# A change to a kernel

A Trainium2 kernel in raw Bass. Each change is traced through the code before it is run; then its result is given, and at the end why.

## The inputs

From the reference program:

~~~python
D_MODEL = 1024
BATCH = 1
SEQ = 256
DEPTH = 1
MOBA_HEAD_DIM = 64
MOBA_HEADS = (D_MODEL // 2) // MOBA_HEAD_DIM
MOBA_WIDTH = MOBA_HEADS * MOBA_HEAD_DIM
MOBA_BLOCK = 256
MOBA_TOPK = 3
Q_BLOCK = 128
GLA_HEADS = 4
GLA_VAL_DIM = (D_MODEL // 2) // GLA_HEADS
GLA_KEY_DIM = GLA_VAL_DIM // 2
GLA_VWIDTH = GLA_HEADS * GLA_VAL_DIM
GLA_KWIDTH = GLA_HEADS * GLA_KEY_DIM
GLA_GATE_RANK = 16
GLA_GATE_TAU = 16.0
GLA_CHUNK = 64
MIX_WIDTH = MOBA_WIDTH + GLA_VWIDTH
IN_COLS = 3 * MOBA_WIDTH + 2 * GLA_KWIDTH + 2 * GLA_VWIDTH + GLA_GATE_RANK
D_FF = 256 * ((8 * D_MODEL // 3 + 255) // 256)
CONV_WIDTH = 3
ROPE_THETA = 10000.0
EPS = 1e-6
MIX_WIDTH_2 = 256
CONV_K = 3
GMLP_GROUPS = 4
GMLP_CHUNK = 128
HEAD_DIM = 64
SB_HEADS = MIX_WIDTH_2 // HEAD_DIM
FOX_HEADS = MIX_WIDTH_2 // HEAD_DIM
N_BRANCH = 4
FFN_HIDDEN = -(-8 * D_MODEL // (3 * 256)) * 256
N_IN = sum(IN_SPLIT_SIZES)
_drawn_inputs = setup_inputs
def setup_inputs(seed=0):
    out = dict(first_inputs(seed))
    for name, value in second_inputs(seed + 1).items():
        if name != "x":
            out[name + "_2"] = value
    return out
def setup_inputs(seed=0):
    import zlib
    import numpy as np
    out = dict(_drawn_inputs(seed))
    spreads = {}
    factors = {'gla_norm_g': 4.744,
     'ffn_norm_g': 3.013,
     'conv_b': 3.082,
     'gmlp_ln_g_2': 5.066,
     'gmlp_ln_b_2': 22.05,
     'fox_q_norm_g_2': 7.994,
     'fox_k_norm_g_2': 8.0,
     'b_spatial_2': 2.783,
     'norm_ffn_g_2': 2.798}
    for name, (base, spread) in spreads.items():
        noise = np.random.default_rng([zlib.crc32(name.encode()), seed]).standard_normal(out[name].shape)
        drawn = base * np.exp(spread * noise) if base else spread * noise
        out[name] = __import__('jax').numpy.asarray(drawn.astype(out[name].dtype))
    for name, factor in factors.items():
        out[name] = (out[name] * factor).astype(out[name].dtype)
    return out
~~~

## The kernel

This version passes the check below. Parts that the changes do not touch are left out, as marked.

~~~python
from contextlib import ExitStack
import numpy as np
import concourse.bass as bass
from concourse import mybir
ALU = mybir.AluOpType
ACT = mybir.ActivationFunctionType
F32 = mybir.dt.float32
F32R = mybir.dt.float32r
AX_X = mybir.AxisListType.X
P = 128
T = 256
TT = T // P
D = 1024
KT = D // P
EPS = 1e-6
NEG = -1e30
HD = 64
SCALE = HD ** -0.5
MOBA_W = 512
MOBA_H = MOBA_W // HD
GLA_H, GLA_K, GLA_V = 4, 64, 128
GLA_KW, GLA_VW, GATE_RANK, GATE_TAU = GLA_H * GLA_K, GLA_H * GLA_V, 16, 16.0
D_FF = 2816
MIX2 = 256
FOX_H = 4
N_BRANCH = 4
SLAB_W = 256
SLAB = KT * SLAB_W
FF = D_FF // SLAB_W
# ... lines 30 to 36 stand in the diff
EARLY = [f"e{n}_{m}" for n in range(2) for m in range(4)]
FFN_ORDER = (["g0", "v0"] + [n for f in range(1, FF - 2) for n in (f"g{f}", f"v{f}", f"d{f - 1}")]
             + [f"{x}{f}" for f in (FF - 2, FF - 1) for x in "gv"] + [f"d{f}" for f in range(FF - 3, FF)])
WARM = 12
TILED = {1: [("ffn1", "g0")], 3: [("ffn2", "g0")]}
FFN_PAIRS = (FF - 3) // 2 - 1
MERGE = [x for m in range(4) for x in ([f"l2_{m}", f"l3_{m}", f"m{m}"] + ([f"o{m - 1}"] if m else []))] + ["o3"]
STREAM = ([("in1", n) for n in IN1] + [("out1", n) for n in OUT1] + [("ffn1", n) for n in FFN_ORDER]
          + [("in2", n) for n in IN2] + [("in2", n) for n in EARLY]
          + [("mix2", n) for n in MERGE] + [("ffn2", n) for n in FFN_ORDER])
NS = len(STREAM)
AT = {key: i for i, key in enumerate(STREAM)}
GLA_LEVELS = [0, 128, 64, 32, 16, 8, 4, 2, 1]
LEVEL_SLAB = {n: max(2, i + 1) for i, n in enumerate(GLA_LEVELS)}
MASKED_LEVELS = [n for n in GLA_LEVELS if n != 128]
LATER_ALONE = 8
C_ID, C_EPS, C_MHALF = 0, 128, 129
C_FIRST = 132
C_NEG, C_ROT, C_COS, C_SIN = (C_FIRST + n for n in (0, 128, 256, 512))
C_LEV = C_FIRST + 768
# ... lines 57 to 63 left out
V_LAY = {}
# ... lines 65 to 74 left out
def build(nc, x_in, slabs_in, vec_in, cst_in, out):
    with ExitStack() as ctx:
# ... lines 77 to 80 left out
        raw = sb("raw", [P, RAW, SLAB])
        hiw = sb("hiw", [P, SPLIT, SLAB], F32R)
        low = sb("low", [P, SPLIT, SLAB], F32R)
        xx = sb("xx", [P, KT, 2, T], F32R)
        xhi, xlo = xx[:, :, 0, :], xx[:, :, 1, :]
        yhi = sb("yhi", [P, KT, T], F32R)
        ylo = sb("ylo", [P, KT, T], F32R)
        h = sb("h", [P, TT, D])
# ... lines 89 to 128 left out
        def s(name):
            if name not in S:
                S[name] = sem(name)
            return S[name]
        raw_full = [sem(f"raw_full{i}") for i in range(RAW)]
        hi_made = sem("hi_made")
        lo_made = sem("lo_made")
# ... lines 136 to 158 left out
        def tenant(name, bank, gives_back=1):
# ... lines 160 to 162 left out
        def bank(name):
            return ps[:, lease[name][0], :]
        def full(name):
            return bank_full[lease[name][0]], lease[name][1]
        def fills(name):
            return bank_full[lease[name][0]], 1
        def frees(name):
            return bank_free[lease[name][0]], 1
        def given_back(name):
            b, _, before, gives_back = lease[name]
            return bank_free[b], before + gives_back
# ... lines 174 to 176 left out
        def take_bank(pe, name):
            b, _, n, _ = lease[name]
            if n:
                pe.wait_ge(bank_free[b], n)
# ... lines 181 to 184 left out
        for i, n in enumerate(IN1):
# ... lines 186 to 202 left out
        for tt in range(TT):
# ... lines 204 to 232 left out
        for i, n in enumerate(EARLY):
# ... lines 234 to 246 left out
        for tt in range(TT):
# ... lines 248 to 255 left out
        def hidden_full(k, f, j, i=None):
            b, use, per_pair = hidden_at(k, f, j)
            n = ffn_lease[k][b][0] + use + 1
            return bank_full[4 + b], n if i is None else n + i * per_pair
        def hidden_free(k, f, j, i=None, done=True):
            b, use, per_pair = hidden_at(k, f, j)
            n = ffn_lease[k][b][1] + (use + done) * FREE[k]
            return bank_free[4 + b], n if i is None else n + i * per_pair * FREE[k]
        def ffn_splits(k, f):
            b = AT[(k, "g0")]
            if f == 0:
                return [b + 3], [], [b + 4], []
            if f == FF - 1:
                return [], [], [b + 3 * FF - 1], [b + 3 * FF] if b + 3 * FF < NS else []
            n = b + 5 + 3 * (f - 1)
            return [n], [n + 1], [n + 2], []
        down_used = {"ffn1": sem("down_used1"), "ffn2": sem("down_used2")}
        proj_used = {"out1": sem("proj_used1"), "mix2": sem("proj_used2")}
        def consumed(n, i=None):
            stage, name = STREAM[n]
# ... lines 276 to 281 stand in the diff
                    return down_used[stage], f + 1 if i is None else f + 1 + 2 * i
                return hidden_full(stage, f, "gv".index(name[0]), i)
            if stage == "out1":
                return proj_used[stage], OUT1.index(name) + 1
            if stage == "mix2" and name[0] == "o":
                return proj_used[stage], int(name[1:]) + 1
            if stage == "mix2" and name[0] == "m":
                return full(f"br{name[1:]}_3")
            if name in EARLY or stage == "mix2":
                return full(f"{name}_1")
            return full(name)
        def piece(at, *shape):
            n = int(np.prod(shape))
            assert at + n <= arena_w, (at, shape)
            v = arena[:, at:at + n]
            if len(shape) == 1:
                return v
            names = "abcd"[:len(shape)]
            return v.rearrange(f"p ({' '.join(names)}) -> p {' '.join(names)}", **dict(zip(names, shape)))
        fg2, junk_two = piece(10240, D), piece(11264, D // 2)
        squared = piece(2048, TT, 2, D // 2)
        junk_whole = piece(2560, D)
        gains, gain = piece(12288, KT, P), st[:, 0:KT]
        hn = [piece(at, TT, D) for at in (12288, 0, 12288, 12288)]
        rows_of = {1: [piece(7680, TT, 256)], 3: [piece(7680, TT, 256)]}
# ... lines 307 to 311 left out
        gv = piece(6912, TT, 2, 256)
        grT = piece(7936, GLA_H, T)
        Adiag = piece(8960, 2, 4, P)
        Aoff = piece(9984, 2, 2, P)
        qpre, mrot = [piece(10496, 2, T), piece(14592, 2, T)], piece(11008, 2, T)
# ... lines 317 to 319 left out
        mv = piece(13568, TT, 2, 256)
# ... lines 321 to 336 left out
        sv = piece(8192, TT, 256)
        fqp, fkp = piece(5632, FOX_H, T), piece(9216, FOX_H, T)
        fv = piece(10240, TT, 256)
        fz = piece(10752, T)
        uT, vt = piece(11264, 2, T), piece(11776, TT, 256)
        vn = piece(12288, TT, 256)
# ... lines 343 to 360 left out
            return full(f"mo{hh // 2}" if hh < 8 else f"fo{(hh - 8) // 2}")
        def column_half(t, c):
            return t.rearrange("p (k c) -> p k c", k=KT)[:, :, c * P:(c + 1) * P]
        def level_halves(t, i):
            L = GLA_LEVELS[1 + i]
            v = t.rearrange("p a b -> p (a b)").rearrange("p (n l) -> p n l", n=2 * T // (2 * L))
            return v[:, :, 0:L], v[:, :, L:2 * L]
        def halves(ap):
            return ap.rearrange("p (a b) -> p a b", b=128)[:, 0:3:2, :]
        block = ctx.enter_context(nc.Block())
        @block.sync
        def _(sp):
            for tt in range(TT):
                sp.dma_start(h[:, tt, :], x_in[tt * P:(tt + 1) * P, :]).then_inc(s(f"x{tt}_in"), 16)
            sp.dma_start(cst[:, 0:C_FIRST], cst_in[:, 0:C_FIRST]).then_inc(s("cst_first_in"), 16)
            sp.dma_start(vec[:, 0:V_FIRST], vec_in[:, 0:V_FIRST]).then_inc(s("vec_first_in"), 16)
            sp.dma_start(raw[:, 0, :], slabs_in[0]).then_inc(raw_full[0], 16)
            for j in range(1, RAW):
                sp.dma_start(raw[:, j, :], slabs_in[j]).then_inc(raw_full[j], 16)
# ... lines 380 to 386 stand in the diff
                    rope_i = ROPED.index(IN1[n - 5])
                    sp.wait_ge(*given_back(IN1[n - 5]))
                    if rope_i >= 2:
                        sp.wait_ge(s("roped"), rope_i - 1)
                    for b in range(4):
                        sp.dma_start(qswap[rope_i % 2][32 * (b ^ 1):32 * (b ^ 1) + 32], qpre[rope_i % 2][32 * b:32 * b + 32])\
                          .then_inc(s(f"swapped{rope_i}"), 16)
            with sp.Fori(4, NS // RAW) as i:
                for j in range(RAW):
                    sp.wait_ge(lo_made, i * RAW + (j + 1 - RAW))
                    sp.dma_start(raw[:, j, :], slabs_in[i * RAW + j]).then_inc(raw_full[j], 16)
            for n in range(NS // RAW * RAW, NS):
                sp.wait_ge(lo_made, n - RAW + 1)
                sp.dma_start(raw[:, n % RAW, :], slabs_in[n]).then_inc(raw_full[n % RAW], 16)
            sp.wait_ge(s("h_made"), 14)
            sp.dma_start(out[0:P, :], h[:, 0, :]).then_inc(s("out_sent"), 16)
            sp.wait_ge(s("h_made"), 15)
            sp.dma_start(out[P:T, 0:D // 2], h[:, 1, 0:D // 2]).then_inc(s("out_sent"), 16)
            sp.wait_ge(s("h_made"), 16)
            sp.dma_start(out[P:T, D // 2:], h[:, 1, D // 2:]).then_inc(s("out_sent"), 16)
            sp.wait_ge(s("out_sent"), 16 * (TT + 1))
        @block.gpsimd
        def _(pool):
# ... lines 410 to 417 left out
            def residual_roots():
                for tt in range(TT):
# ... lines 420 to 434 left out
            pool.wait_ge(*given_back("gk"))
            pool.wait_ge(s("gates_summed"), 1)
            for i, L in enumerate(GLA_LEVELS[1:]):
# ... lines 438 to 447 left out
            for tt in range(TT):
# ... lines 449 to 456 left out
            for tt in range(TT):
# ... lines 458 to 460 left out
            for j, dst in enumerate((fqp, fkp)):
# ... lines 462 to 466 left out
            for tt in range(TT):
                inverse_roots(3, tt)
        @block.scalar
        def _(act):
            me = Chain("act_step")
            def rnd(n, i=None):
                act.wait_ge(raw_full[n % RAW], 16 * (n // RAW + 1) if i is None else 16 * (n // RAW + 1) + i * 32)
                if n >= SPLIT:
                    act.wait_ge(*consumed(n - SPLIT, i))
                act.activation(hiw[:, n % SPLIT, :], raw[:, n % RAW, :], ACT.Copy).then_inc(hi_made, 1)
# ... lines 477 to 493 left out
            def first_turned():
                for kt in range(KT):
                    act.wait_ge(*full(f"n0_{kt // 2}"))
                    act.activation(xhi[:, kt, :], bank(f"n0_{kt // 2}")[:, kt % 2 * T:(kt % 2 + 1) * T], ACT.Copy,
# ... lines 498 to 506 left out
            def tile_turned(n, tt):
                for kt in range(KT):
# ... lines 509 to 511 left out
                    act.activation(xhi[:, kt, tt * P:(tt + 1) * P], bank(name)[:, k * P:(k + 1) * P], ACT.Copy,
# ... lines 513 to 517 left out
            def evacuate(name, dst, func=ACT.Copy, scale=1.0):
                act.wait_ge(*full(name))
                src = bank(name)
                if len(dst.shape) == 3:
                    src = src.rearrange("p (a b) -> p a b", a=dst.shape[1])
                return act.activation(dst, src, func, scale=scale).then_inc(*frees(name))
# ... lines 524 to 531 left out
            act.wait_ge(raw_full[0], 16)
            for c in range(2):
                act.activation(column_half(hiw[:, 0, :], c), column_half(raw[:, 0, :], c), ACT.Copy)\
# ... lines 535 to 539 left out
            evacuate("gq", gqT, scale=SCALE)
# ... lines 541 to 549 left out
            evacuate("gk", gkT)
# ... lines 551 to 566 left out
                act.activation(pex[hh % 2][:, 128:384], bank(f"{pre}{hh % 8}")[:, 128:384], ACT.Exp, scale=SCALE,
                               bias=st[:, c + 1:c + 2], accum_out=st[:, c + 3:c + 4])\
                   .then_inc(*frees(f"{pre}{hh % 8}"))
            def turned_name(hh):
                return f"mt{hh}" if hh < 8 else f"ft{hh - 8}"
            def turned_probs(hh, pt):
                name = turned_name(hh)
                act.wait_ge(*full(name))
                if hh % 8 >= 2:
                    act.wait_ge(*pv_done(hh - 2))
                act.activation(pt[hh % 2], bank(name)[:, 0:384], ACT.Copy).then_inc(*frees(name))
            def head_out(name, chunk):
                act.wait_ge(*full(name))
                act.activation(yhi[:, chunk, :], bank(name)[:, 0:T], ACT.Copy).then_inc(s("head_hi"), 1)
            def gla_norm(j):
                act.wait_ge(*full(f"gs{j}"))
                act.activation(orr[j], bank(f"gs{j}").rearrange("p (a b) -> p a b", a=2), ACT.Ln,
                               scale=1.0 / GLA_V, bias=eps).then_inc(*frees(f"gs{j}"))
                act.wait_ge(*given_back(f"gs{j}"))
                act.activation(orr[j], orr[j], ACT.Exp, scale=-0.5).then_inc(s("o_rstd"), 1)
# ... lines 587 to 594 stand in the diff
            decay(1)
            for k in range(2, 12):
                name = IN1[k]
                if name in ROPED:
# ... lines 599 to 605 stand in the diff
                        act.activation(osq[j], bank(f"go{j}").rearrange("p (a b) -> p a b", a=2),
                                       ACT.Square).then_inc(s("o_sq"), 1)
                        evacuate(f"go{j}", og[j])
                if k < 11:
                    rnd(k + 3)
                if k == 2:
                    diag01()
                if 2 <= k <= 7:
                    decay(k)
                if k == 11:
                    for j in range(2):
                        gla_norm(j)
                if k >= 6:
                    turned_probs(k - 6, pt1)
                if k >= 5:
                    softmax_head(k - 5, "ms", pex1)
                if k in (8, 10):
                    head_out(f"mo{(k - 8) // 2}", (k - 8) // 2)
            act.wait_ge(*given_back("gr1"))
            tables("silu_and_others")
            act.activation(grT, grT, ACT.Silu).then_inc(s("silu_gates"), 1)
# ... lines 627 to 636 left out
            first_ffn = AT[("ffn1", "g0")]
# ... lines 638 to 640 left out
            for tt in range(TT):
# ... lines 642 to 732 left out
            b2 = AT[("in2", IN2[0])]
# ... lines 734 to 762 left out
            def fox_norms():
                for j, n in enumerate(("fqs", "fks")):
# ... lines 765 to 775 left out
            for k in range(19):
                if k < 11 and IN2[k] in ("sq", "sk", "sv", "fv", "cc", "u", "v"):
                    evacuate(IN2[k], {"sq": sqT, "sk": skT, "sv": sv, "fv": fv, "cc": cc, "u": uT, "v": vt}[IN2[k]])
# ... lines 779 to 807 left out
                if k == 15:
# ... lines 809 to 811 left out
                    for tt in range(TT):
# ... lines 813 to 815 left out
            base = AT[("mix2", "l2_0")]
# ... lines 817 to 823 left out
            for m in range(4):
# ... lines 825 to 828 left out
                for j in range(2):
                    rnd_to(AT[("mix2", f"l{2 + j}_{m}")] + 3)
# ... lines 831 to 833 left out
                rnd_to(AT[("mix2", f"m{m}")] + 3)
# ... lines 835 to 838 left out
                if m:
                    rnd_to(AT[("mix2", f"o{m - 1}")] + 3)
            rnd_to(AT[("ffn2", "g0")] + 1)
            square(3, 0, 0)
            for tt in range(TT):
# ... lines 844 to 846 left out
            rnd_to(AT[("ffn2", "g0")] + 2)
# ... lines 848 to 850 left out
        def _(dve):
            me = Chain("dve_step")
            def res(n, i=None):
                dve.wait_ge(hi_made, n + 1 if i is None else n + 1 + 6 * i)
                dve.tensor_tensor(low[:, n % SPLIT, :], raw[:, n % RAW, :], hiw[:, n % SPLIT, :].bitcast(F32),
                                  ALU.subtract).then_inc(lo_made, 1)
            def first_rows():
                dve.wait_ge(s("x1_in"), 16)
                half = h[:, 1, D // 2:]
                dve.tensor_tensor_reduce(junk_dve, half, half, 1.0 / D, EPS, ALU.mult, ALU.add,
                                         stat(0, 2)).then_inc(s("ssq1_made"), 1)
                for tt in range(TT):
                    dve.wait_ge(s("rstd_made"), tt + 1)
                    for nh in range(2):
                        cols = slice(nh * 512, (nh + 1) * 512)
                        dve.tensor_scalar(hn[0][:, tt, cols], h[:, tt, cols], norm_scale(0, tt), None, ALU.mult)\
                           .then_inc(s("rows_scaled"), 1)
            def first_turned():
                for kt in range(KT):
                    dve.wait_ge(s("xhi_made"), (kt | 1) + 1)
                    dve.scalar_tensor_tensor(
                        out=xlo[:, kt, :], in0=bank(f"n0_{kt // 2}")[:, kt % 2 * T:(kt % 2 + 1) * T],
                        scalar=V("ng0")[:, kt:kt + 1], in1=xhi[:, kt, :].bitcast(F32), op0=ALU.mult,
# ... lines 874 to 879 left out
            def half_sum(n):
                dve.wait_ge(s("h_made"), 4 * (n - 1) + 2)
                dve.wait_ge(s("eps_added"), 1 if n == 1 else 2)
                half = h[:, 0, D // 2:]
                dve.tensor_tensor_reduce(junk_dve, half, half, 1.0 / D, stat(n, 2), ALU.mult, ALU.add,
# ... lines 885 to 906 left out
            def tile_turned(n, tt, kts):
                for kt in kts:
# ... lines 909 to 911 left out
                    t_ = slice(tt * P, (tt + 1) * P)
                    dve.scalar_tensor_tensor(
                        out=xlo[:, kt, t_], in0=bank(name)[:, k * P:(k + 1) * P],
                        scalar=V(f"ng{n}")[:, kt:kt + 1], in1=xhi[:, kt, t_].bitcast(F32), op0=ALU.mult,
# ... lines 916 to 948 left out
            for (dst, src), (hi, _) in zip(small_parts(sml), small_parts(smh)):
                dve.tensor_tensor(dst, src, hi.bitcast(F32), ALU.subtract).then_inc(s("small_lo"), 1)
            first_turned()
            dve.wait_ge(s("half_hi"), 1)
            dve.tensor_tensor(column_half(low[:, 0, :], 0), column_half(raw[:, 0, :], 0),
                              column_half(hiw[:, 0, :], 0).bitcast(F32), ALU.subtract).then_inc(s("half_lo"), 1)
            dve.wait_ge(hi_made, 1)
            dve.tensor_tensor(column_half(low[:, 0, :], 1), column_half(raw[:, 0, :], 1),
                              column_half(hiw[:, 0, :], 1).bitcast(F32), ALU.subtract).then_inc(lo_made, 1)
# ... lines 958 to 970 left out
            def level_scores(L):
                n = MASKED_LEVELS.index(L)
# ... lines 973 to 990 left out
            def rope(i, name, dst):
                dve.wait_ge(*given_back(name))
                me.step(dve, dve.tensor_tensor(dst, qpre[i % 2], C(C_COS, T).unsqueeze(1).broadcast_to([P, 2, T]), ALU.mult))
# ... lines 994 to 1024 left out
            def gla_gated(j):
                dve.wait_ge(s("silu_gates"), 1)
                for c in range(2):
                    hh = 2 * j + c
                    ins = dve.scalar_tensor_tensor(out=orr[j][:, c, :], in0=orr[j][:, c, :],
                                                   scalar=V("glag")[:, hh:hh + 1], in1=grT[:, hh, :], op0=ALU.mult,
# ... lines 1031 to 1036 left out
            for k in range(1, 12):
# ... lines 1038 to 1046 left out
                for i, n in enumerate(ROPED):
                    if IN1.index(n) + 1 == k:
# ... lines 1049 to 1072 left out
            first_ffn = AT[("ffn1", "g0")]
# ... lines 1074 to 1190 left out
            b2 = AT[("in2", IN2[0])]
            weighted_norm((down_used["ffn1"], FF), b2 + 1)
            res(b2 + 2)
            for tt in range(TT):
# ... lines 1195 to 1219 left out
            def fox_normed(j):
# ... lines 1221 to 1223 left out
                for par in range(2):
                    r = slice(64 * par, 64 * par + 64)
# ... lines 1226 to 1248 left out
            def layer_norm_sums():
                dve.wait_ge(s("v_gelu"), 2)
                me.step(dve, dve.tensor_scalar(st[:, 28:30], st[:, 42:44], -1.0 / MIX2, None, ALU.mult))
                for tt in range(TT):
                    ins = dve.tensor_scalar(vn[:, tt, :], vt[:, tt, :], st[:, 28 + tt:29 + tt], None, ALU.add)
                me.step(dve, ins)
                for tt in range(TT):
# ... lines 1256 to 1258 left out
            def layer_norm():
                dve.wait_ge(s("v_rstd"), 1)
                for tt in range(TT):
# ... lines 1262 to 1329 left out
            for m in range(4):
                for j in range(2):
                    for c in range(2):
                        gate_sum(f"l{2 + j}_{m}", c, sgl[m % 2][:, j, c * T:(c + 1) * T])
                    res_to(AT[("mix2", f"l{2 + j}_{m}")] + 3)
                for n in range(N_BRANCH):
                    if n == N_BRANCH - 1:
                        res_to(AT[("mix2", f"m{m}")] + 2)
# ... lines 1338 to 1358 left out
                res_to(AT[("mix2", f"m{m}")] + 3)
                if m:
                    res_to(AT[("mix2", f"o{m - 1}")] + (3 if m < 3 else 2))
            norm(3, (proj_used["mix2"], 4))
            res_to(AT[("ffn2", "g0")] + 2)
# ... lines 1364 to 1367 left out
        def _(pe):
# ... lines 1369 to 1371 left out
            def first_turn():
                for q in range(4):
                    take_bank(pe, f"n0_{q}")
                keep_clock("n0_3", WARM)
                pe.wait_ge(s("cst_first_in"), 16)
                for tt in range(TT):
                    for kt in range(KT):
# ... lines 1379 to 1382 left out
                        if tt == TT - 1 and kt % 2:
                            mm.then_inc(*fills(f"n0_{kt // 2}"))
            def turn_tile(n, tt):
                for kt in range(KT):
                    name, k = turned_at(n, tt, kt)
                    if k == 0:
                        take_bank(pe, name)
# ... lines 1390 to 1392 left out
                    if kt == KT - 1 or turned_at(n, tt, kt + 1)[1] == 0:
                        mm.then_inc(*fills(name))
            def tile_slab(norm, i, tt, middle=None):
                name, n = f"rows{norm}_{i}_{tt}", AT[TILED[norm][i]]
                hi, lo = slab_views(n, KT)
                t_ = slice(tt * P, (tt + 1) * P)
                take_bank(pe, name)
                o = bank(name)[:, 0:256]
                pe.wait_ge(lo_made, n + 1)
                for kt in range(KT):
                    if kt % 2 == 0:
                        pe.wait_ge(s("xhi_made"), KT + 16 * (norm - 1) + 8 * tt + kt + 2)
                    pe.matmul(o, xhi[:, kt, t_], hi[:, kt, :], start=kt == 0, stop=False)
                    pe.matmul(o, xhi[:, kt, t_], lo[:, kt, :], start=False, stop=False)
                if middle is not None:
                    middle()
                for kt in range(KT):
# ... lines 1410 to 1412 left out
                    mm = pe.matmul(o, xlo[:, kt, t_], hi[:, kt, :], start=False, stop=kt == KT - 1)
                mm.then_inc(*fills(name))
            def turn_back(norm, i, o):
                for tt in range(TT):
                    pe.wait_ge(*given_back(f"rows{norm}_{i}_{tt}"))
                for tt in range(TT):
# ... lines 1419 to 1425 left out
            def three(o, whi, wlo, mhi, mlo, start, stop):
                pe.matmul(o, whi, mhi, start=start, stop=False)
                pe.matmul(o, whi, mlo, start=False, stop=False)
                return pe.matmul(o, wlo, mhi, start=False, stop=stop)
            def slab_views(n, rows):
                return [t[:, n % SPLIT, :].rearrange("p (k c) -> p k c", k=rows) for t in (hiw, low)]
            def feature_major(o, n, norm=None):
                hi, lo = slab_views(n, KT)
                for c in range(2):
                    for kt in range(KT):
                        turned(norm if c == 0 else None, kt)
                        cc_ = slice(c * P, (c + 1) * P)
                        mm = three(o[:, c * T:(c + 1) * T], hi[:, kt, cc_], lo[:, kt, cc_], xhi[:, kt, :],
                                   xlo[:, kt, :], kt == 0, kt == KT - 1)
                return mm
            def feature_major_wide(banks, n, low_made, middle=None):
                hi, lo = slab_views(n, KT)
                for c in range(2):
                    cc_ = slice(c * P, (c + 1) * P)
                    for kt in range(KT):
                        pe.matmul(banks[:, c, :], hi[:, kt, cc_], xx[:, kt].rearrange("p a b -> p (a b)"),
# ... lines 1447 to 1450 left out
                for c in range(2):
                    cc_ = slice(c * P, (c + 1) * P)
                    for kt in range(KT):
                        mm = pe.matmul(banks[:, c, 0:T], lo[:, kt, cc_], xhi[:, kt, :], start=False, stop=kt == KT - 1)
                return mm
            def gate_slab(stage, name):
                n = AT[(stage, name)]
                hi, lo = slab_views(n, KT)
                pe.wait_ge(lo_made, n + 1)
                for c in range(2):
                    take_bank(pe, f"{name}_{c}")
                    o, cc_ = bank(f"{name}_{c}"), slice(c * P, (c + 1) * P)
                    for kt in range(KT):
                        pe.matmul(o, hi[:, kt, cc_], xx[:, kt].rearrange("p a b -> p (a b)"), start=kt == 0, stop=False)
                    for kt in range(KT):
                        mm = pe.matmul(o[:, 0:T], lo[:, kt, cc_], xhi[:, kt, :], start=False, stop=kt == KT - 1)
                    mm.then_inc(*fills(f"{name}_{c}"))
            def value_tile(name, tt, parts, last=True):
                n = AT[("in2", name)]
                hi, lo = slab_views(n, KT)
                t_ = slice(tt * P, (tt + 1) * P)
                o = bank(name)[:, tt * 256:(tt + 1) * 256]
                mm = None
                for part in parts:
                    if part == "high":
                        pe.wait_ge(hi_made, n + 1)
                    elif part in ("both", "low"):
                        pe.wait_ge(lo_made, n + 1)
                    for kt in range(KT):
                        stop = last and part == parts[-1] and kt == KT - 1
                        if part in ("high", "both"):
                            if kt % 2 == 0:
                                pe.wait_ge(s("xhi_made"), KT + 16 + 8 * tt + kt + 2)
                            mm = pe.matmul(o, xhi[:, kt, t_], hi[:, kt, :], start=kt == 0, stop=False)
                        if part in ("low", "both"):
                            mm = pe.matmul(o, xhi[:, kt, t_], lo[:, kt, :], start=False, stop=stop)
                        if part == "second":
# ... lines 1488 to 1490 left out
                            mm = pe.matmul(o, xlo[:, kt, t_], hi[:, kt, :], start=False, stop=stop)
                return mm
            def feature_major_late(o, n):
                hi, lo = slab_views(n, KT)
                for c in range(2):
                    for kt in range(KT):
                        for m in (xhi, xlo):
                            pe.matmul(o[:, c * T:(c + 1) * T], hi[:, kt, c * P:(c + 1) * P], m[:, kt, :],
                                      start=c == 0 and kt == 0 and m is xhi, stop=False)
                pe.wait_ge(lo_made, n + 1)
                for c in range(2):
                    for kt in range(KT):
                        mm = pe.matmul(o[:, c * T:(c + 1) * T], lo[:, kt, c * P:(c + 1) * P], xhi[:, kt, :], start=False,
                                       stop=c == 1 and kt == KT - 1)
                return mm
            def feature_half(o, n, c):
                hi, lo = slab_views(n, KT)
                cc_ = slice(c * P, (c + 1) * P)
                for kt in range(KT):
                    mm = three(o[:, c * T:(c + 1) * T], hi[:, kt, cc_], lo[:, kt, cc_], xhi[:, kt, :], xlo[:, kt, :],
                               kt == 0, kt == KT - 1)
                return mm
            def token_major(o, n, middle=None):
                hi, lo = slab_views(n, KT)
                for tt in range(TT):
                    if tt and middle is not None:
                        middle()
                    for kt in range(KT):
                        t_ = slice(tt * P, (tt + 1) * P)
# ... lines 1520 to 1525 stand in the diff
                pe.wait_ge(lo_made, n + 1)
                ins = how(bank(name), n) if norm is None else how(bank(name), n, norm)
                ins.then_inc(*fills(name))
            def small_product(name, cols, norm=None):
                take_bank(pe, name)
                pe.wait_ge(s("small_lo"), 2)
                for kt in range(KT):
                    turned(norm, kt)
                    mm = three(bank(name)[:, 0:T], smh[:, kt, cols], sml[:, kt, cols], xhi[:, kt, :], xlo[:, kt, :],
                               kt == 0, kt == KT - 1)
                mm.then_inc(*fills(name))
            def out_quarter(n, q, chunks, yh, yl, acc, first, last):
                hi, lo = slab_views(n, 2)
                tt, nh = q // 2, q % 2
                for j in range(2):
                    mm = three(acc, yh[:, chunks[j], tt * P:(tt + 1) * P], yl[:, chunks[j], tt * P:(tt + 1) * P],
                               hi[:, j, nh * 512:(nh + 1) * 512], lo[:, j, nh * 512:(nh + 1) * 512],
                               first and j == 0, last and j == 1)
                if last and q < 3:
                    mm.then_inc(s("quarter_out"), 1)
                return mm
            def out_slab(n, chunks, yh, yl, accs, first, last, middle=None):
                for q in range(4):
                    if q in (1, 2) and middle is not None:
                        middle[q - 1]()
                    mm = out_quarter(n, q, chunks, yh, yl, accs[q], first, last)
# ... lines 1552 to 1554 left out
            small_product("gg", slice(0, 128), 0)
            take_bank(pe, "gq")
            keep_clock("gq", 2)
            pe.wait_ge(s("half_lo"), 1)
            feature_half(bank("gq"), AT[("in1", "gq")], 0)
            pe.wait_ge(lo_made, 1)
            feature_half(bank("gq"), AT[("in1", "gq")], 1).then_inc(*fills("gq"))
            take_bank(pe, "z")
# ... lines 1563 to 1567 left out
            mm.then_inc(*fills("z"))
            project("in1", "gk", feature_major)
            def level(L):
                if L:
                    i = GLA_LEVELS.index(L) - 1
                    pe.wait_ge(s("level_scaled"), i + 1)
                    q_ = k_ = Dl[i % 2]
                else:
                    pe.wait_ge(*given_back("gq"))
                    pe.wait_ge(*given_back("gk"))
                    q_, k_ = gqT, gkT
                for par in range(2):
                    take_bank(pe, f"lev{L}_{par}")
                last = [None, None]
                for c in range(2):
                    for blk in range(1 if L == 128 else 2):
                        for par in range(2):
                            o, r = bank(f"lev{L}_{par}"), slice(64 * par, 64 * par + 64)
                            b = slice(blk * P, (blk + 1) * P)
# ... lines 1587 to 1592 left out
                for par in range(2):
                    last[par].then_inc(*fills(f"lev{L}_{par}"))
            pe.wait_ge(s("cst_rest_in"), 16)
            def softmax_scores(p):
                pair = [(bank(f"ms{i}"), slice(64 * (i % 2), 64 * (i % 2) + 64)) for i in (2 * p, 2 * p + 1)]
                for i in (2 * p, 2 * p + 1):
                    take_bank(pe, f"ms{i}")
                pe.wait_ge(s("roped"), 2 if p < 2 else 4)
                for o, r in pair:
                    pe.matmul(o[:, 0:P], qT[r, p, 0:P], kT[r, p, 0:P], start=True, stop=True)
                for i, (o, r) in enumerate(pair):
                    pe.matmul(o[:, P:3 * P], qT[r, p, P:T], kT[r, p, :], start=True, stop=True)\
                      .then_inc(*fills(f"ms{2 * p + i}"))
            def turn_probs(hh, name, pex):
                take_bank(pe, name)
# ... lines 1608 to 1610 left out
                mm.then_inc(*fills(name))
            def values(name, heads):
                take_bank(pe, name)
                for par, (pt, v0, v1) in enumerate(heads):
                    pe.matmul(bank(name)[64 * par:64 * par + 64, 0:T], v0, pt[:, 0:T], start=True, stop=False)
                for par, (pt, v0, v1) in enumerate(heads):
                    mm = pe.matmul(bank(name)[64 * par:64 * par + 64, P:T], v1, pt[:, T:T + P], start=False, stop=True)
                mm.then_inc(*fills(name))
            def moba_values(p):
                for i in (2 * p, 2 * p + 1):
                    pe.wait_ge(*given_back(f"mt{i}"))
                cols = [slice((i % 4) * HD, (i % 4 + 1) * HD) for i in (2 * p, 2 * p + 1)]
                values(f"mo{p}", [(pt1[j], mv[:, 0, p // 2, cols[j]], mv[:, 1, p // 2, cols[j]]) for j in range(2)])
            def gla_values(hh):
                name, o = f"go{hh // 2}", hh % 2 * T
                if hh % 2 == 0:
                    take_bank(pe, name)
                cols = slice((hh % 2) * GLA_V, (hh % 2 + 1) * GLA_V)
                par, c = hh % 2, hh // 2
                pe.matmul(bank(name)[:, o:o + P], gv[:, 0, hh // 2, cols], Adiag[:, par, 2 * c, :], start=True, stop=True)
                pe.matmul(bank(name)[:, o + P:o + T], gv[:, 0, hh // 2, cols], Aoff[:, par, c, :], start=True, stop=False)
                mm = pe.matmul(bank(name)[:, o + P:o + T], gv[:, 1, hh // 2, cols], Adiag[:, par, 2 * c + 1, :],
                               start=False, stop=True)
                if hh % 2:
                    mm.then_inc(*fills(name))
            def gla_sums(j):
                take_bank(pe, f"gs{j}")
                pe.wait_ge(s("o_sq"), j + 1)
                pe.matmul(bank(f"gs{j}"), ones, osq[j].rearrange("p a b -> p (a b)"), start=True, stop=True)\
# ... lines 1640 to 1651 stand in the diff
                    for j in range(2):
                        gla_sums(j)
                if k >= 5 and k % 2:
                    softmax_scores((k - 5) // 2)
                for L in levels_after.get(k, []):
                    level(L)
# ... lines 1658 to 1664 stand in the diff
                k, s_ = int(n[1:]), AT[("out1", n)]
                if c == 0:
                    for q in range(4):
                        take_bank(pe, f"w1_{q}")
                if k < 2:
                    pe.wait_ge(*given_back(f"mo{2 * k + 1}"))
                else:
                    pe.wait_ge(s("gy_lo"), k - 1)
                pe.wait_ge(lo_made, s_ + 1)
                out_slab(s_, (2 * k, 2 * k + 1), yhi, ylo, [bank(f"w1_{q}") for q in range(4)], c == 0,
                         c == len(OUT1) - 1, middle)\
# ... lines 1676 to 1682 stand in the diff
            out_1(3)
            def ffn_up(k, f, i=None, parts=2):
                n = AT[(k, f"g{f}")]
                for j in range(parts):
                    pe.wait_ge(*hidden_free(k, f, j, i, done=False))
                    halves_made = n + j + 1 if i is None else n + j + 1 + 6 * i
                    pe.wait_ge(hi_made, halves_made)
                    up_made = feature_major_wide(wide_hidden(j), n + j, (lo_made, halves_made))
                    up_made.then_inc(hidden_full(k, f, j)[0], 1)
            def last_up():
                n = AT[("ffn1", f"v{FF - 1}")]
                pe.wait_ge(*hidden_free("ffn1", FF - 1, 1, done=False))
                pe.wait_ge(lo_made, n + 1)
                hi, lo = slab_views(n, KT)
                for c in range(2):
                    cc_ = slice(c * P, (c + 1) * P)
                    for kt in range(KT):
                        mm = three(last_hidden(c), hi[:, kt, cc_], lo[:, kt, cc_], xhi[:, kt, :], xlo[:, kt, :], kt == 0,
                                   kt == KT - 1)
                mm.then_inc(hidden_full("ffn1", FF - 1, 1)[0], 1)
            def ffn_up_first(k):
                norm, n = {"ffn1": 1, "ffn2": 3}[k], AT[(k, "v0")]
# ... lines 1705 to 1712 left out
                feature_major_wide(wide_hidden(1), n, (lo_made, n + 1), back).then_inc(hidden_full(k, 0, 1)[0], 1)
            def ffn_down(k, f, i=None):
                n = AT[(k, f"d{f}")]
                if f == 0:
                    for q in range(4):
                        take_bank(pe, f"{k}_acc{q}")
                pe.wait_ge(s(f"g_lo_{k}"), f + 1 if i is None else f + 1 + 2 * i)
                pe.wait_ge(lo_made, n + 1 if i is None else n + 1 + 6 * i)
# ... lines 1721 to 1746 left out
            def ffn_down_last_two(k):
                for tt in range(TT):
                    for f in (FF - 2, FF - 1):
                        n, par = AT[(k, f"d{f}")], f % 2
                        pe.wait_ge(s(f"g_lo_{k}"), f + 1)
                        pe.wait_ge(lo_made, n + 1)
# ... lines 1753 to 1760 left out
            def stick_scores(p):
                pair = [(bank(f"ss{i}"), slice(64 * (i % 2), 64 * (i % 2) + 64)) for i in (2 * p, 2 * p + 1)]
                for i in (2 * p, 2 * p + 1):
                    take_bank(pe, f"ss{i}")
                pe.wait_ge(*given_back("sk"))
                for o, r in pair:
                    pe.matmul(o[:, 0:T], skT[r, p, 0:P], sqT[r, p, :], start=True, stop=True)
                for i, (o, r) in enumerate(pair):
                    pe.matmul(o[:, T:T + P], skT[r, p, P:T], sqT[r, p, P:T], start=True, stop=True)\
                      .then_inc(*fills(f"ss{2 * p + i}"))
            def stick_sums(i):
                name = f"sr{i}"
                take_bank(pe, name)
                pe.wait_ge(s("stick_soft"), i + 1)
                pe.matmul(bank(name)[:, 0:3 * P], C(C_SUF), Lt[i % 2], start=True, stop=False)
                pe.matmul(bank(name)[:, P:2 * P], ones, Lt[i % 2][:, 2 * P:3 * P], start=False, stop=True)\
                  .then_inc(*fills(name))
            def stick_values(p):
                pe.wait_ge(s("stick_w"), 2 * p + 2)
                cols = [slice(i * HD, (i + 1) * HD) for i in (2 * p, 2 * p + 1)]
                values(f"so{p}", [(wt[j], sv[:, 0, cols[j]], sv[:, 1, cols[j]]) for j in range(2)])
            def fox_scores(i):
                name = f"fs{i}"
                take_bank(pe, name)
# ... lines 1785 to 1789 left out
                mm.then_inc(*fills(name))
            def fox_values(p):
                for i in (2 * p, 2 * p + 1):
                    pe.wait_ge(*given_back(f"ft{i}"))
                cols = [slice(i * HD, (i + 1) * HD) for i in (2 * p, 2 * p + 1)]
                values(f"fo{p}", [(pt2[j], fv[:, 0, cols[j]], fv[:, 1, cols[j]]) for j in range(2)])
            def fox_norm(j):
                name = ("fqs", "fks")[j]
                take_bank(pe, name)
                pe.wait_ge(s("f_sq"), j + 1)
                pe.matmul(bank(name), C(C_HEAD), fsq[j].rearrange("p a b -> p (a b)"), start=True, stop=True)\
                  .then_inc(*fills(name))
            def spatial_gate():
                take_bank(pe, "gm")
                pe.wait_ge(s("v_normed"), 1)
                wsp = V("wsp").rearrange("p (a b) -> p a b", a=4)
                for g in range(4):
                    r = slice(64 * (g % 2), 64 * (g % 2) + 64)
# ... lines 1808 to 1811 left out
                mm.then_inc(*fills("gm"))
            for k, name in enumerate(IN2 + EARLY):
                how = token_major if name == "fv" else feature_major
                if k == 0:
                    take_bank(pe, "v")
                    value_tile("v", 0, ("both", "second"))
                    take_bank(pe, "sv")
# ... lines 1819 to 1821 left out
                    value_tile("sv", 0, ("low",))
                    value_tile("v", 1, ("second",)).then_inc(*fills("v"))
                elif k == 1:
                    value_tile("sv", 1, ("both", "second")).then_inc(*fills("sv"))
                elif name in EARLY:
                    gate_slab("in2", name)
                else:
                    project("in2", name, how)
                if k == 3:
                    small_product("f", slice(16, 144))
# ... lines 1832 to 1850 left out
            def mix_out(m):
                n = AT[("mix2", f"o{m}")]
                if m == 0:
                    for q in range(4):
                        take_bank(pe, f"w2_{q}")
                pe.wait_ge(s("merged_lo"), m + 1)
                pe.wait_ge(lo_made, n + 1)
# ... lines 1858 to 1860 left out
            for m in range(4):
                for j in range(2):
                    gate_slab("mix2", f"l{2 + j}_{m}")
                n_ = AT[("mix2", f"m{m}")]
                pe.wait_ge(lo_made, n_ + 1)
# ... lines 1866 to 1869 left out
                hi, lo = [t[:, n_ % SPLIT, :].rearrange("p (n k c) -> p n k c", n=4, k=2) for t in (hiw, low)]
                for n in range(N_BRANCH):
                    take_bank(pe, f"br{m}_{n}")
                    for c in range(2):
                        for k in range(2):
                            c_ = slice(c * P, (c + 1) * P)
                            mm = three(bank(f"br{m}_{n}")[:, c * T:(c + 1) * T], hi[:, n, k, c_], lo[:, n, k, c_],
                                       yhi[:, 2 * n + k, :], ylo[:, 2 * n + k, :], k == 0, k == 1)
                    mm.then_inc(*fills(f"br{m}_{n}"))
# ... lines 1879 to 1883 left out
def constants():
# ... lines 1885 to 1888 left out
    half = HD // 2
    for k in range(P):
        if k % HD < half:
            c[k + half, C_ROT + k] = -1
        else:
            c[k - half, C_ROT + k] = 1
    freq = (1.0 / (np.float32(10000.0) ** (np.arange(0, HD, 2, dtype=np.float32) / np.float32(HD)))).astype(np.float32)
    ang = (np.arange(T, dtype=np.float32)[None, :] * freq[np.arange(P) % half][:, None]).astype(np.float32)
    c[:, C_COS:C_COS + T] = np.cos(ang)
    c[:, C_SIN:C_SIN + T] = np.sin(ang)
    for n, L in enumerate(MASKED_LEVELS):
# ... lines 1900 to 1917 left out
IN1_AT = {"mq0": 0, "mq1": 256, "mk0": 512, "mk1": 768, "mv0": 1024, "mv1": 1280, "gq": 1536, "gk": 1792, "gv0": 2048,
          "gv1": 2304, "gr0": 2560, "gr1": 2816}
# ... lines 1920 to 1922 left out
def slab(stage, name, w):
    k = int(name[1:]) if name[1:].isdigit() else 0
    if stage == "in1":
        return columns(w["w_in"], IN1_AT[name])
    if stage == "in2":
# ... lines 1928 to 1930 left out
    if stage == "out1":
        return rows(w["w_out"], k)
    if stage == "mix2":
# ... lines 1934 to 1938 left out
    up, down = ("w_ffn_up", "w_ffn_down") if stage == "ffn1" else ("w_ffn_in_2", "w_ffn_out_2")
# ... lines 1940 to 1944 left out
def small_inputs(w):
    v = np.zeros((P, V_W), np.float32)
    def put(name, a):
        lo, hi = V_LAY[name]
        v[0:a.shape[0], lo:hi] = a
    for n, name in enumerate(("attn_norm_g", "ffn_norm_g", "norm_mix_g_2", "norm_ffn_g_2")):
# ... lines 1951 to 1972 left out
def kernel(**inputs):
# ... lines 1974 to 1979 left out
    arrays = {
        "in_x": np.ascontiguousarray(w["x"][0]),
        "in_slabs": np.stack([slab(stage, name, w).reshape(P, SLAB) for stage, name in STREAM]),
# ... lines 1983 to 1991 left out
~~~

## The check

Each version is built for the chip and then run in the instruction-level simulator with its race detector on. The run must end, and the outputs must be finite and agree with the reference within bounds. A version can fail by a data race, a semaphore race, a deadlock, NaN or inf, wrong values, a read of memory that it has not written, or a refusal by the build. The simulator fills memory that was never written with NaN and refuses most reads of bytes that still belong to an earlier tile.

## Change 1, to the kernel above

~~~diff
--- before.py
+++ after.py
@@ -30,7 +30,8 @@
 RAW = 3
 OUT1_BANKS = (0, 1, 3, 4)
 SPLIT = 3
-IN1 = ["gq", "gk", "mq0", "mk0", "mv0", "mq1", "mk1", "mv1", "gv0", "gv1", "gr0", "gr1"]
+IN1 = ["gq", "gk", "mq0", "mk0", "mq1", "mk1", "mv0", "mv1", "gv0", "gv1", "gr0", "gr1"]
+VALUE_PAIRS = [("mv0", "mv1"), ("gv0", "gv1")]
 ROPED = ["mq0", "mk0", "mq1", "mk1"]
 IN2 = ["v", "sv", "sq", "sk", "fq", "fk", "fv", "cc", "cx", "cb", "u"]
 OUT1 = ["o0", "o2", "o3", "o1"]
@@ -276,6 +277,9 @@
             for norm, slabs in TILED.items():
                 if (stage, name) in slabs:
                     return full(f"rows{norm}_{slabs.index((stage, name))}_1")
+            for i, (first, _) in enumerate(VALUE_PAIRS):
+                if (stage, name) == ("in1", first):
+                    return s("pair_started"), i + 1
             if stage in FREE:
                 f = int(name[1:])
                 if name[0] == "d":
@@ -380,7 +384,15 @@
             sp.dma_start(cst[:, C_FIRST:], cst_in[:, C_FIRST:]).then_inc(s("cst_rest_in"), 16)
             for n in range(RAW, 4 * RAW):
                 sp.wait_ge(lo_made, n - RAW + 1)
-                sp.dma_start(raw[:, n % RAW, :], slabs_in[n]).then_inc(raw_full[n % RAW], 16)
+                pairs = [p for p in VALUE_PAIRS if IN1[n] in p]
+                if pairs:
+                    first = AT[("in1", pairs[0][0])]
+                    half = slice((n - first) * SLAB // 2, (n - first + 1) * SLAB // 2)
+                    sp.dma_start(raw[:, n % RAW, :].rearrange("p (s c) -> p s c", s=2),
+                                 slabs_in[first:first + 2, :, half].rearrange("s p c -> p s c"))\
+                      .then_inc(raw_full[n % RAW], 16)
+                else:
+                    sp.dma_start(raw[:, n % RAW, :], slabs_in[n]).then_inc(raw_full[n % RAW], 16)
                 if n == 2 * RAW - 1:
                     sp.dma_start(vec[:, V_FIRST:], vec_in[:, V_FIRST:]).then_inc(s("vec_rest_in"), 16)
                 if IN1[n - 5] in ROPED:
@@ -587,8 +599,8 @@
             def gla_hi(j):
                 act.wait_ge(s("gy_made"), j + 1)
                 act.activation(yhi[:, 4 + 2 * j:6 + 2 * j, :], orr[j], ACT.Copy).then_inc(s("gy_hi"), 1)
-            DST = {"mq0": qpre[0], "mk0": qpre[1], "mq1": qpre[0], "mk1": qpre[1], "mv0": mv[:, :, 0, :],
-                   "mv1": mv[:, :, 1, :], "gv0": gv[:, :, 0, :], "gv1": gv[:, :, 1, :], "gr0": grT[:, 0:2, :],
+            DST = {"mq0": qpre[0], "mk0": qpre[1], "mq1": qpre[0], "mk1": qpre[1], "mv0": mv[:, 0],
+                   "mv1": mv[:, 1], "gv0": gv[:, 0], "gv1": gv[:, 1], "gr0": grT[:, 0:2, :],
                    "gr1": grT[:, 2:4, :]}
             ropes = 0
             decay(0)
@@ -599,7 +611,11 @@
                     if ropes >= 2:
                         act.wait_ge(s("roped"), ropes - 1)
                     ropes += 1
-                evacuate(name, DST[name])
+                pairs = [p for p in VALUE_PAIRS if name in p]
+                if pairs and name == pairs[0][1]:
+                    evacuate(pairs[0][0], DST[pairs[0][0]])
+                if not pairs or name == pairs[0][1]:
+                    evacuate(name, DST[name])
                 if k == 10:
                     for j in range(2):
                         act.wait_ge(*full(f"go{j}"))
@@ -1520,6 +1536,22 @@
                         mm = three(o[:, tt * 256:(tt + 1) * 256], xhi[:, kt, t_], xlo[:, kt, t_], hi[:, kt, :],
                                    lo[:, kt, :], kt == 0, kt == KT - 1)
                 return mm
+            def value_pair(pair, part):
+                n = AT[("in1", pair[part])]
+                hi, lo = [t[:, n % SPLIT, :].rearrange("p (s k c) -> p s k c", s=2, k=KT // 2) for t in (hiw, low)]
+                pe.wait_ge(lo_made, n + 1)
+                for tt in range(TT):
+                    if part == 0:
+                        take_bank(pe, pair[tt])
+                    t_ = slice(tt * P, (tt + 1) * P)
+                    for j in range(KT // 2):
+                        kt = part * KT // 2 + j
+                        mm = three(bank(pair[tt]), xhi[:, kt, t_], xlo[:, kt, t_], hi[:, :, j, :], lo[:, :, j, :],
+                                   kt == 0, kt == KT - 1)
+                    if part:
+                        mm.then_inc(*fills(pair[tt]))
+                if part == 0:
+                    mm.then_inc(s("pair_started"), 1)
             def project(stage, name, how, norm=None):
                 n = AT[(stage, name)]
                 take_bank(pe, name)
@@ -1640,12 +1672,16 @@
                   .then_inc(*fills(f"gs{j}"))
             for k in range(2, 12):
                 name = IN1[k]
-                project("in1", name, token_major if name[1] == "v" else feature_major)
+                if name[1] == "v":
+                    value_pair(*next((p, p.index(name)) for p in VALUE_PAIRS if name in p))
+                else:
+                    project("in1", name, feature_major)
                 if k == 10:
                     for par in range(2):
                         pe.wait_ge(*given_back(f"lev{GLA_LEVELS[-1]}_{par}"))
                     pe.wait_ge(*given_back("lev128_1"))
-                    pe.wait_ge(*given_back("gv1"))
+                    for name_ in VALUE_PAIRS[1]:
+                        pe.wait_ge(*given_back(name_))
                     for hh in range(GLA_H):
                         gla_values(hh)
                 if k == 11:
@@ -1658,7 +1694,8 @@
                 if k >= 6:
                     turn_probs(k - 6, f"mt{k - 6}", pex1)
                 if k in (8, 10):
-                    pe.wait_ge(*given_back("mv0"))
+                    for name_ in VALUE_PAIRS[0]:
+                        pe.wait_ge(*given_back(name_))
                     moba_values((k - 8) // 2)
             def out_1(c, middle=None):
                 n = OUT1[c]
@@ -1676,7 +1713,6 @@
                     .then_inc(proj_used["out1"], 1)
             out_1(0)
             turn_probs(6, "mt6", pex1)
-            pe.wait_ge(*given_back("mv1"))
             moba_values(2)
             out_1(1)
             out_1(2, (lambda: turn_probs(7, "mt7", pex1), lambda: moba_values(3)))
~~~

### Trace

1. The diff, hunk by hunk.
- IN1 becomes gq0 gk1 mq0:2 mk0:3 mq1:4 mk1:5 mv0:6 mv1:7 gv0:8 gv1:9 gr0:10 gr1:11; `VALUE_PAIRS` is new.
- `consumed` for mv0 and gv0 returns `s("pair_started")`, 1 and 2.
- SP loads slabs 6 to 9 as halves of two slabs, in `raw` slots 0, 1, 2, 0.
- ACT destinations become `mv[:, 0]`, `mv[:, 1]`, `gv[:, 0]`, `gv[:, 1]`, and both banks of a pair are evacuated at its second name.
- PE gets `value_pair`, which uses `hiw`, `low` and two PSUM banks.
- PE waits: both gv banks at k=10 and both mv banks at k=8 and 10; the late mv1 wait goes.

2. Slab contents. A slab is 2048 columns, viewed as k=8 by c=256. For n=6, `half` is 0:1024, so kt 0..3 of mv0 and mv1. For n=7 it is 1024:2048, kt 4..7. Slabs 8 and 9 repeat this for gv. The destination `"p (s c) -> p s c"` with s=2 puts mv0's part at columns 0:1024 and mv1's at 1024:2048. PE reads `"p (s k c)"` with s=2, k=4, c=256: the same bytes. Both DMA patterns are [128, 2, 1024], the SBUF side steps partitions only in dim 0, the inner run is contiguous and the increment is 16. The load is complete and legal.

3. Arithmetic. Part 0 takes kt = 0..3 and part 1 takes kt = 4..7. `part * KT // 2` is 0 or 4. For each token tile the bank receives 512 columns: s=0 is mv0's 256, s=1 is mv1's. `kt == 0` starts the group and `kt == KT - 1` stops it. Is the group damaged while open across the k=6 tail? A start clears bits in its own 2 KiB bank only, so damage needs another tenant in either bank, which is a lease question (step 5). Output is 512 fp32, exactly one bank.

4. Operand form: output `bank(pair[tt])` is [128, 512] while the moving operand `hi[:, :, j, :]` is [128, 2, 256] with s step 1024. Would this be refused? The partition is dim 0 and the later dims are element steps, an encoding the Trainium skill's SBUF page describes as legal. The product counts agree at 512, within the moving limit. Whether the builder insists on equal ranks is not stated by the Trainium skill; no printed line refuses it. Some risk stays.

5. Banks. Part 0 does `take_bank(pe, pair[tt])` for both. If both names shared a bank, or another tenant lay between them, PE would stop. The lease lines are left out. The names are now adjacent in IN1 (6,7 and 8,9), which the old mv0 (4) and mv1 (7) were not. No printed line puts them on one bank. Previous tenants, if projections, are up to mk1, evacuated at ACT k=5, before anything ACT needs from PE k=6. For gv the previous mv banks are freed at ACT k=7, before PE k=8. No cycle appears in the printed part.

6. Reuse of `hiw`/`low`. ACT k=6 runs `rnd(9)`, waiting `consumed(6)` = pair_started >= 1. The increment sits on the last matmul of part 0, tt=1. Matmuls complete in program order by the Trainium skill's TensorE page, so all reads of slot 0 for both token tiles are done. `res(9)` waits `hi_made` 10, hence follows it. ACT k=7 runs `rnd(10)` on `full("mv1")`: last matmul of part 1, reading slot 1. k=8: `rnd(11)` waits pair_started >= 2, from PE k=8; k=9: `rnd(12)` waits full gv1. Only PE increments pair_started, at 1 then 2. Slot reuse closes.

7. ACT against PE. At ACT k=6 there is no evacuation; `rnd(9)` waits PE k=6 part 0, which needs `lo_made` 7 and banks. Slab 6 was rounded at ACT k=3. At ACT k=7 full mv0 and mv1 need PE part 1 with `lo_made` 8, rounded at ACT k=4. PE k=6 `turn_probs(0)` needs `softmax_head(0)` at ACT k=5. No circle there. Each name is filled once and freed once.

8. Rope timing moves up by one for mq1 and mk1. ACT k=4 overwrites `qpre[0]` after roped >= 1; ACT k=5 overwrites `qpre[1]` after roped >= 2. Rope 0 is at DVE k=3 (index 2 plus 1), rope 1 at k=4. Can they wait on ACT in turn? Rope 0 needs the SP swap at n=7, behind lo_made >= 5 and given_back mq0 (ACT k=2). Rope 1 needs n=8, lo_made >= 6 and given_back mk0 (ACT k=3). Those residues need slabs 4 and 5, rounded by ACT k=2. DVE's own lines before the rope in each trip are left out; by k=4 ACT has rounded up to slab 6 before the rope 0 wait, and up to 7 before the rope 1 wait.

9. SP continues: n=9 swaps mq1 after given_back mq1 (ACT k=4) and roped >= 1, so `qswap[0]` is free. n=10 swaps mk1 after given_back (ACT k=5) and roped >= 2. n=11 has IN1[6]=mv0, no swap. Slab 9, needed at ACT k=6, is issued before the n=9 swap waits; slab 10, needed at k=7, waits only on earlier work. For n=3 and 4, IN1[-2] and IN1[-1] are gr0 and gr1, not roped. `Fori` begins at slab 12 with lo_made >= 10. The stream count is unchanged.

10. Rope consumers. `softmax_scores(0)` at PE k=5 waits roped 2; ropes 0 and 1 depend on slabs 2 and 3. p=2 at k=9 waits 4; rope 3 is at DVE k=6, using mk1 at index 5. Ropes 2 and 3 come earlier, but scores 0 and 1 read `qT[r, p]` with p 0 or 1. Where `dst` points for mq1 is left out.

11. Evacuation layout. `mv = piece(13568, TT, 2, 256)`; `mv[:, 0]` is [P, 2, 256], three-dimensional, so `src` becomes a=2, b=256. This gives token tile 0, slab s, column c. `moba_values` reads `mv[:, 0, p // 2, cols]` and `mv[:, 1, p // 2, cols]`: tile, slab, head column. The same holds for `gv[:, 0, hh // 2, cols]`. Layout unchanged for readers.

12. Waits before readers. `moba_values(0)` at k=8 now reads tiles from both banks and waits given_back of both, made at ACT k=7. The removed mv1 wait before `moba_values(2)` is covered by that. `gla_values` at k=10 waits both gv banks, freed at ACT k=9. gv1's write stays at k=9; gv0 moves from k=8 to 9 and mv0 from 4 to 7, both before first reads. `hn[0]` overlaps mv (12288:14336), but its transposes precede every projection on PE, and full mv0 follows them.

13. Forecast. Nothing printed fails. The riskiest new access is `rnd(9)` overwriting hiw slot 0 while a pair is open; `mm.then_inc(s("pair_started"), 1)` on the last part 0 matmul closes it. Residual doubt rests on the hidden leases, the hidden DVE loop head, and the 2-D output against a 3-D moving operand. A pass is expected.

Verdict before the run: it passes the check (chance of passing: 80 in 100).

### Result

The version deadlocked.

~~~text
DeadlockException: Deadlock detected!
simulate(): machine quiescent with 13 timeline(s) still parked — deadlock:
  Core 0: DVE waits for ACT, ACT waits for PE, PE waits for DVE.
  The program has branches, so an instruction said to be still to come may never run.
  Core 0: DVE is stuck at I-1587 (TensorTensor, kernel.py:871): hi_made (Sem103) is 20 and must be >= 21. ACT I-518 (Activation, kernel.py:488) would add 1, but ACT is stuck at it; 72 more instructions would add to it.
  Core 0: ACT is stuck at I-518 (Activation, kernel.py:488): bank_full6 (Sem112) is 12 and must be >= 13. PE I-3808 (Matmult, kernel.py:1470) would add 1, but comes 94 instructions after I-3697, where PE is stuck; 23 more instructions wou
~~~

## Trying a fix

The DVE message belongs to `res(20)`: `hi_made` is 20 and must reach 21. The ACT message belongs to `rnd(20)`, which waits on `consumed(17)`, the slab ("ffn1", "v0"): `bank_full6` is 12 and must reach 13. The PE part is cut off. The change's `for i, (first, _) in enumerate(VALUE_PAIRS):` rebinds the parameter `i` of `consumed(n, i=None)`. Slab 17 returns from neither early test, so `hidden_full` receives i = 1 instead of None and adds one `per_pair`. ACT then waits for a later PE product, which needs data likely held behind DVE's `res(20)`. Calls with a loop index are damaged too, since 1 replaces it, also in the `down_used` count. A repair has to preserve `i` for both later returns; a separate loop name does so at the source.

~~~diff
--- before.py
+++ after.py
@@ -278,7 +278,7 @@
                 if (stage, name) in slabs:
                     return full(f"rows{norm}_{slabs.index((stage, name))}_1")
-            for i, (first, _) in enumerate(VALUE_PAIRS):
+            for pair_at, (first, _) in enumerate(VALUE_PAIRS):
                 if (stage, name) == ("in1", first):
-                    return s("pair_started"), i + 1
+                    return s("pair_started"), pair_at + 1
             if stage in FREE:
                 f = int(name[1:])
~~~

`consumed(17)` again passes None, so the wait drops by `per_pair` to a count PE has already reached, and calls inside loops recover their own index. The pair waits keep counts 1 and 2, and no instruction or buffer is added. The run had already passed the whole in1 stage. What remains is a fault in a later stage or in values, hidden by the early stop, perhaps from left-out leases that follow the new IN1 order. A pass is likely. Chance of passing: 90 in 100.

The patched version passed the check.

The run confirms the scope repair: with `pair_at` the whole check passes, on the simulator only, as the patched version was not run on a chip. The patch cures the fault and gives up nothing of the change; the paired slabs, loads and banks stay. The message itself says that PE waits for DVE, but which wait holds PE is cut off, so that detail stays likely. The size of `per_pair` comes from left-out lines too. The run does not test the loop-index calls on their own.

## Why change 1 failed

The deciding rule is Python's, seen in the code: a `for` target inside a function rebinds a parameter of that name, and the last value outlives the loop. Before the change, the printed loop over `TILED` bound only `norm` and `slabs`, so None or a trip index reached the returns intact. A chip would hang too (not run): the Trainium skill's "Debugging Trainium Hangs" names unsatisfiable semaphore waits as a hang cause.

The trace in hindsight. Step 6 went wrong. It evaluated `consumed(6)` and its neighbours, all `in1` calls, and never read on to the next printed lines, `return down_used[stage], f + 1 if i is None else f + 1 + 2 * i` and `return hidden_full(stage, f, "gv".index(name[0]), i)`. The signature `def consumed(n, i=None):` is printed as well. One hand call, `consumed(17)`, would have shown `i` leaving the loop as 1.

Step 1 listed the hunk only by its return values, which hid the rebinding. Step 13 said that nothing printed fails, which is false. It ranked the `hiw` reuse as the riskiest access and put the doubt on leases, the DVE loop head and operand rank.

To carry over. When a change adds a Python loop inside a function, check whether a loop variable reuses a parameter or another local name that is read after the loop starts, and call the function by hand for a case that falls through the loop.
